# A change to a kernel

A Trainium2 kernel in Tile. Each change is traced through the code before it is run; then its result is given, and at the end why.

## The inputs

From the reference program:

~~~python
D_MODEL = 1024
BATCH = 1
SEQ = 512
DEPTH = 2
N_MIXERS = 2
N_HEADS = 4
QK_DIM = D_MODEL // (2 * N_HEADS)
V_DIM = D_MODEL // N_HEADS
CHUNK = 128
GATE_CAP = 15.0
CONV_WIDTH = 3
D_FF = 4 * D_MODEL
EPS = 1e-6
N_MLSTM_LAYERS = (DEPTH + 1) // 2
N_CONV_LAYERS = DEPTH // 2
QK_COLS = N_HEADS * QK_DIM
MLSTM_IN = 2 * QK_COLS + 2 * D_MODEL + 2 * N_HEADS
CONV_IN = 3 * D_MODEL
DEPTH_2 = 1
GRID_W = 64
CTX_LEN = 256
H_A = 8
KV_A = 2
G_A = H_A // KV_A
DH_A = 64
WINDOW = 128
BLOCK = 128
BAND = BLOCK + 2 * WINDOW
H_B = 8
NOPE_B = 64
ROPE_B = 32
V_B = 64
Q_RANK = 384
KV_RANK = 256
MLA_SCALE = (NOPE_B + ROPE_B) ** -0.5
W_QA = H_A * DH_A
W_KA = KV_A * DH_A
W_VA = KV_A * DH_A
IN_WIDTHS = (W_QA, W_KA, W_VA, Q_RANK, KV_RANK, ROPE_B)
IN_DIM = sum(IN_WIDTHS)
SPLIT_POINTS = tuple(int(v) for v in np.cumsum(IN_WIDTHS)[:-1])
MIX_DIM = H_A * DH_A + H_B * V_B
N_EXPERTS = 16
CAP_FACTOR = 2
D_FF_2 = 512
ROPE_BASE = 10000.0
_drawn_inputs = setup_inputs
def setup_inputs(seed=0):
    out = dict(first_inputs(seed))
    for name, value in second_inputs(seed + 1).items():
        if name != "x":
            out[name + "_2"] = value
    return out
def setup_inputs(seed=0):
    import zlib
    import numpy as np
    out = dict(_drawn_inputs(seed))
    spreads = {}
    factors = {'ctx_2': 7.424,
     'c_ctx_2': 3.073,
     'b_mod_2': 8.0,
     'norm_attn_2': 8.0,
     'norm_ffn_2': 8.0,
     'sink_2': 8.0,
     'q_norm_2': 8.0,
     'kv_norm_2': 8.0,
     'w_q_up_2': 6.826}
    for name, (base, spread) in spreads.items():
        noise = np.random.default_rng([zlib.crc32(name.encode()), seed]).standard_normal(out[name].shape)
        drawn = base * np.exp(spread * noise) if base else spread * noise
        out[name] = __import__('jax').numpy.asarray(drawn.astype(out[name].dtype))
    for name, factor in factors.items():
        out[name] = (out[name] * factor).astype(out[name].dtype)
    return out
~~~

## The kernel

This version passes the check below. Parts that the changes do not touch are left out, as marked.

~~~python
from contextlib import ExitStack
import numpy as np
import concourse.bass as bass
import concourse.tile as tile
from concourse import mybir
from concourse._compat import with_exitstack
F32 = mybir.dt.float32
F32R = mybir.dt.float32r
BF = mybir.dt.bfloat16
I32 = mybir.dt.int32
AF = mybir.ActivationFunctionType
OP = mybir.AluOpType
AX = mybir.AxisListType
PSUM = bass.MemoryType.PSUM
S = 512
D = 1024
KD = D // 128
NH = 4
DFF = 4 * D
EPS = 1e-6
NEG = -1e30
class Net:
    def __init__(self, ctx, tc, a):
        self.ctx, self.tc, self.nc, self.a = ctx, tc, tc.nc, a
        self.cst = ctx.enter_context(tc.tile_pool(name="cst", bufs=1))
        self.smp = ctx.enter_context(tc.tile_pool(name="smp", bufs=1))
# ... lines 27 to 30 left out
    def open_sb(self, name, bufs, side=None):
        g = self.tc.tile_pool(name=name, bufs=2, reuse_waits="tile", side=side)
        self.pools[name] = g
        pool = g.__enter__()
        for tag, n in bufs.items():
            self.tags[tag] = (pool, n)
    def open_ps(self, name, n):
        self.nps = n
        self.psn = name
        self.pools["ps"] = self.tc.tile_pool(name=name, bufs=n, space=PSUM, reuse_waits="tile")
        self.ps = self.pools["ps"].__enter__()
    def close(self, key):
        self.pools.pop(key).__exit__(None, None, None)
    def t(self, shape, dt=F32, tag="t"):
        self.n += 1
        pool, bufs = self.tags[tag]
        return pool.tile(shape, dt, name=f"{tag}{self.n}", tag=tag, bufs=bufs)
    def p(self, shape=(128, 512), dt=F32):
        self.n += 1
        return self.ps.tile(list(shape), dt, name=f"ps{self.n}", tag="ps", bufs=self.nps)
    def p2(self):
        self.n += 1
        return self.ps.tile([128, 1024], F32, name=f"pw{self.n}", tag="pw", bufs=2)
    def c(self, shape, dt=F32, name=None):
        self.n += 1
# ... lines 56 to 62 stand in the diff
            raw = self.t([128, k, n], tag="raw")
            nc.sync.dma_start(raw, src.rearrange("(k p) n -> p k n", p=128))
        out = []
        kk = min(k, 1024 // n)
        for k0 in range(0, k, kk):
            h = self.t([128, kk, n], F32R, tag=tags[0])
            lo = self.t([128, kk, n], F32R, tag=tags[1])
            nc.scalar.copy(h, raw[:, k0:k0 + kk])
            (eng or nc.vector).tensor_sub(lo, raw[:, k0:k0 + kk], h.bitcast(F32))
            out += [(h[:, j], lo[:, j]) for j in range(kk)]
        return out
    def mm3(self, out, st, mv, first, last):
        mm = self.nc.tensor.matmul
        mm(out, st[0], mv[0], start=first, stop=False)
        mm(out, st[0], mv[1], start=False, stop=False)
        mm(out, st[1], mv[0], start=False, stop=last)
    def split(self, src, g, n=S):
        nc = self.nc
        h = self.t([128, n], F32R, tag="op")
        lo = self.t([128, n], F32R, tag="op")
        if g is None:
            nc.scalar.copy(h, src)
            nc.vector.tensor_sub(lo, src, h.bitcast(F32))
        else:
            nc.scalar.activation(h, src, AF.Copy, scale=g)
            nc.vector.scalar_tensor_tensor(lo, src, g, h.bitcast(F32), op0=OP.mult, op1=OP.subtract)
        return h, lo
    def consts(self):
        nc, a = self.nc, self.a
        self.ident = self.c([128, 128], name="ident")
        nc.sync.dma_start(self.ident, a["k_ident"])
        self.identb = self.c([128, 128], BF, name="identb")
        nc.vector.tensor_copy(self.identb, self.ident)
        self.ones = self.c([128, 1], name="ones")
        nc.vector.memset(self.ones, 1.0)
# ... lines 98 to 100 left out
    def vectors(self):
# ... lines 102 to 117 left out
        nc.tensor.transpose(pv[:, 0:64], v1[0:64], self.ident[0:64, 0:64])
        nc.vector.tensor_copy(vc[:, 0:64], pv[:, 0:64])
        def rest():
            pv = self.p()
            nc.tensor.transpose(pv[:, 0:48], v3[0:48], self.ident[0:48, 0:48])
            nc.tensor.transpose(pv[:, 128:197], v2[0:69], self.ident[0:69, 0:69])
# ... lines 124 to 129 left out
    def rstd_cols(self, ms, w, scale):
        v = self.nc.vector
        s, y, q = (self.sm([128, w]) for _ in range(3))
        v.tensor_scalar(s, ms, scale, EPS, op0=OP.mult, op1=OP.add)
        if self.logs:
            self.nc.scalar.activation(y, ms, AF.Ln, scale=scale, bias=self.eps)
            self.nc.scalar.activation(y, y, AF.Exp, scale=-0.5)
            v.tensor_mul(q, y, y)
            v.scalar_tensor_tensor(q, q, -0.5, s, op0=OP.mult, op1=OP.mult)
            v.scalar_tensor_tensor(y, q, 1.5, y, op0=OP.add, op1=OP.mult)
            return y
        b = self.sm([128, w], I32)
        v.tensor_scalar(b, s.bitcast(I32), 1, None, op0=OP.logical_shift_right)
        v.tensor_scalar(y.bitcast(I32), b, -1.0, 1597463007.0, op0=OP.mult, op1=OP.add)
        for _ in range(3):
            v.tensor_mul(q, y, y)
            v.scalar_tensor_tensor(q, q, -0.5, s, op0=OP.mult, op1=OP.mult)
            v.scalar_tensor_tensor(y, q, 1.5, y, op0=OP.add, op1=OP.mult)
        return y
    HALF = (slice(0, 256), slice(256, 512))
    class Sumsq:
        def __init__(self, net, n=8):
# ... lines 152 to 158 stand in the diff
            i = self.cnt[lo]
            for h in range(lo, hi):
                self.cnt[h] += 1
# ... lines 162 to 168 stand in the diff
    def rstd(self, acc, d=D, n=4, copy=True):
        cols, pc = self.colsum(acc, d, n)
        return cols, self.bcast_rows(cols, n, copy, pc if n < 4 else None)
    def colsum(self, acc, d=D, n=4, fold=None):
        nc = self.nc
        pc = self.p()
        for c in range(n):
            nc.tensor.matmul(pc[:, c:c + 1], acc[:, c * 128:(c + 1) * 128], self.ones, start=True, stop=True)
        if fold is None:
            return self.rstd_cols(pc[:, :n], n, 1.0 / d), pc
        f, f2 = fold
        ms = self.sm([128, n])
        nc.vector.tensor_mul(ms, pc[:, :n], f2)
        cols = self.rstd_cols(ms, n, 1.0)
        nc.vector.tensor_mul(cols, cols, f)
        return cols, pc
    def factor(self, cols, power):
        v = self.nc.vector
        f, f2 = cols, self.sm([128, 4])
        if power == 2:
            f = self.sm([128, 4])
            v.tensor_mul(f, cols, cols)
        v.scalar_tensor_tensor(f2, f, 1.0 / D, f, op0=OP.mult, op1=OP.mult)
        return f, f2
    def bcast_rows(self, cols, n, copy=True, pb=None, tag="t"):
# ... lines 194 to 196 left out
        for c in range(n):
            nc.tensor.transpose(pb[:, o + c * 128:o + (c + 1) * 128], cols[:, c:c + 1].to_broadcast([128, 128]), self.ident)
        if not copy:
            return pb[:, o:o + n * 128]
        rb = self.t([128, n * 128], tag=tag)
        nc.scalar.copy(rb, pb[:, o:o + n * 128])
# ... lines 203 to 213 left out
    def start(self, first):
        nc, xt = self.nc, self.xt
        ops = []
        for k in range(KD):
            pt = self.p()
            for c in range(4):
                nc.tensor.transpose(pt[:, c * 128:(c + 1) * 128], xt[c, k // 4][:, (k % 4) * 128:(k % 4) * 128 + 128], self.ident)
            ops.append(self.split(pt, self.g(0, 0, k)))
            (nc.scalar.copy if k % 2 else nc.vector.tensor_copy)(self.x[:, k], pt)
            first(k, ops[k])
        ssq = self.sm([128, 8])
        for c in range(4):
            for h in range(2):
                sq = self.t([128, 512])
                nc.scalar.activation(sq, xt[c, h], AF.Square, accum_out=ssq[:, 2 * c + h:2 * c + h + 1])
        ss = self.sm([128, 4])
        sv = ssq.rearrange("p (c h) -> p c h", h=2)
        nc.vector.tensor_add(ss, sv[:, :, 0], sv[:, :, 1])
        return ops, self.rstd_cols(ss, 4, 1.0 / D)
    class Boundary:
        def __init__(self, net, mm, evac, y, ss, gpost, gnext=None, fold=None, squares=True):
            self.net, self.mm, self.evac, self.y, self.ss, self.gpost, self.gnext = net, mm, evac, y, ss, gpost, gnext
            self.fold = fold
            self.sq = [None] * KD if squares else None
            self.ops = [(net.t([128, S], F32R, tag="op"), net.t([128, S], F32R, tag="op")) for _ in range(KD)] if gnext else None
            self.acc = net.t([128, S], tag="acc") if squares else None
# ... lines 240 to 242 left out
        def colsum(self, hf):
            fold = self.fold and [f[:, 2 * hf:2 * hf + 2] for f in self.fold]
            self.c = self.net.colsum(self.ss.acc[:, self.net.HALF[hf]], n=2, fold=fold)
        def bcast(self):
            self.rb = self.net.bcast_rows(self.c[0], 2, False, self.c[1])
        def residual(self, hf, ks):
            net, nc = self.net, self.net.nc
            sl = net.HALF[hf]
            for k in ks:
                t = net.t([128, 256], tag="th")
                nc.vector.scalar_tensor_tensor(t, self.y[k][:, sl], self.gpost(k), self.rb, op0=OP.mult, op1=OP.mult)
                xk = net.x[:, k, sl]
                if self.ops is None:
                    (nc.vector if k % 2 else nc.gpsimd).tensor_add(xk, xk, t)
                else:
                    nc.vector.tensor_add(xk, xk, t)
                    h, lo = self.ops[k][0][:, sl], self.ops[k][1][:, sl]
                    nc.scalar.activation(h, xk, AF.Copy, scale=self.gnext(k))
# ... lines 261 to 266 left out
        def squares(self, hf, eng=None):
# ... lines 268 to 276 left out
    def boundary(self, mm, evac, y, ss, gpost, gnext, wnext, fold=None, late=False):
# ... lines 278 to 304 left out
        cols, _ = self.colsum(b.acc)
        return b.ops, ps, lambda: cols
    def boundary_out(self, mm, evac, y, ss, gpost, fill, fold):
# ... lines 308 to 325 left out
        ca, _ = self.colsum(b.acc[:, self.HALF[0]], n=2)
# ... lines 327 to 331 left out
    def gemm(self, p, wp, cs, ops, nk=KD, sl=None):
        for k in range(nk):
            o = ops[k] if sl is None else (ops[k][0][:, sl], ops[k][1][:, sl])
            self.mm3(p, (wp[k][0][:, cs], wp[k][1][:, cs]), o, k == 0, k == nk - 1)
    def mlstm(self):
# ... lines 337 to 345 left out
        ops, cols = self.start(first)
# ... lines 347 to 356 left out
        cs = self.cs = self.c([128, 2, KD], name="csilu")
# ... lines 358 to 367 left out
        nc.scalar.activation(z, z, AF.Tanh, scale=1.0 / 15.0, bias=bg15)
# ... lines 369 to 414 left out
        pc = self.p()
# ... lines 416 to 456 left out
        def values(h):
# ... lines 458 to 460 left out
            tokmajor(1024 + h * 256, lambda c, o: nc.scalar.activation(v[c // 2][:, c % 2, 0:256], o, AF.Copy,
                                                                       scale=cols[:, c:c + 1]))
            return v
        def gate_o(h):
            og = [self.t([128, 2, 256], tag="og") for _ in range(2)]
            tokmajor(2048 + h * 256, lambda c, o: nc.scalar.activation(og[c // 2][:, c % 2], o, AF.Sigmoid,
                                                                       scale=cols[:, c:c + 1]))
            return og
        def stage_b(h, P, qi, kw, v):
# ... lines 470 to 473 left out
            for c in range(4):
# ... lines 475 to 490 left out
                sq = self.t([128, 256])
# ... lines 492 to 503 left out
        def stage_c(h, num, comb, og):
            pT = [self.p() for _ in range(2)]
# ... lines 506 to 523 left out
    def out_proj(self, w, ops, gpost, gnext, wnext, fold=None):
        nc = self.nc
        y, ss = [], self.Sumsq(self)
# ... lines 527 to 548 left out
        return self.boundary(mm, evac, y, ss, gpost, gnext, wnext, fold, late=True)
    def mlp(self, l, ops, pu0, gpost, gnext, wnext, filler, fill=None):
# ... lines 551 to 555 left out
        ss = self.Sumsq(self)
        N = (slice(0, 128), slice(128, 256))
        def act(u, src):
            t = self.t([128, S])
            nc.scalar.activation(t, src, AF.Relu)
            sq = self.t([128, S])
            nc.scalar.activation(sq, t, AF.Square)
            h, lo = u
# ... lines 564 to 628 left out
    def conv(self, ops, pc0, cols):
# ... lines 630 to 633 left out
        for j in range(4):
            if j == 0:
                pc = pc0[0:2]
            else:
                wc = self.wpiece(w[:, D + j * 256:D + (j + 1) * 256], KD, 256)
                pc = [self.p() for _ in range(2)]
# ... lines 640 to 649 left out
            pbs = [self.p() for _ in range(2)]
            for hh in range(2):
                self.gemm(pbs[hh], wb, N[hh], ops)
            cx = []
            for hh in range(2):
                t1 = self.t([128, S])
                nc.scalar.copy(t1, pc[hh])
                nc.vector.tensor_mul(t1, t1, px[hh])
                cx.append(t1)
            if j == 0:
                fold = self.factor(cols(), 1)
                c2 = self.sm([128, 4])
                nc.vector.tensor_mul(c2, fold[0], fold[0])
                rb2 = self.bcast_rows(c2, 4, tag="rb")
            for hh in range(2):
# ... lines 665 to 670 left out
                nc.scalar.activation(yv, u[:, 0:S], AF.Copy, scale=self.wconv(0, kk))
                nc.vector.scalar_tensor_tensor(yv, u[:, 1:S + 1], self.wconv(1, kk), yv, op0=OP.mult, op1=OP.add)
                nc.vector.scalar_tensor_tensor(yv, u[:, 2:S + 2], self.wconv(2, kk), yv, op0=OP.mult, op1=OP.add)
# ... lines 674 to 676 left out
    def small_weights(self, src, k, n, pad, tag):
# ... lines 678 to 680 left out
        nc.sync.dma_start(raw[:, :, pad:], src.rearrange("(k p) n -> p k n", p=128))
        h = self.t([128, k, pad + n], F32R, tag=tag)
        lo = self.t([128, k, pad + n], F32R, tag=tag)
        nc.scalar.copy(h, raw)
        nc.vector.tensor_sub(lo, raw, h.bitcast(F32))
        return [(h[:, i], lo[:, i]) for i in range(k)]
    def block1(self):
# ... lines 688 to 691 left out
        self.open_sb("W", {"raw": 3, "wh": 4, "wl": 4}, side="right")
        self.open_sb("Q", {"op": 28, "t": 16, "th": 6, "acc": 2, "rb": 1})
# ... lines 694 to 699 left out
        self.cmask = self.t([128, 512], BF, tag="one1")
# ... lines 701 to 726 left out
        g = lambda l, n: (lambda k: self.g(l, n, k))
        wu, wc = a["w_mlp_up"], a["w_in_conv"][0]
        nx = self.out_proj(a["w_out_mlstm"][0], hops, g(0, 1), g(0, 2), [wu[0][:, 0:256], wu[0][:, 256:512]])
        self.close("P1")
        self.open_sb("P2", {"b4": 4, "u": 4})
        self.open_sb("R2", {"wkr": 2}, side="right")
        filler = self.mods()
        nx = self.mlp(0, *nx[:2], g(0, 3), g(1, 0), [wc[:, D:D + 256], wc[:, 2 * D:2 * D + 256]], filler)
        hops, fold = self.conv(*nx)
        nx = self.out_proj(a["w_out_conv"][0], hops, g(1, 1), g(1, 2), [wu[1][:, 0:256], wu[1][:, 256:512]], fold)
        return self.mlp(1, *nx[:2], g(1, 3), None, [], filler, self.ctx_gemms())
    def mods(self):
        nc, a = self.nc, self.a
# ... lines 740 to 747 stand in the diff
                nc.tensor.matmul(p[32 * i:32 * i + 32, 0:256], ones, a_, start=True, stop=True, tile_position=(0, 32 * i),
                                 skip_group_check=True)
            t = self.t([128, 256])
            nc.scalar.copy(t, p[:, 0:256])
            return t
        def columns(t, j, nv):
            p = self.p()
            for f in range(2):
                nc.tensor.transpose(p[:, f * 128:f * 128 + 128], t[:, f * 128:f * 128 + 128], self.ident)
            col = p[:, 0:256].rearrange("p (f i r) -> p f i r", f=2, i=4)[:, :, :, 0]
            if nv == 2:
                for jj in range(2):
                    nc.vector.tensor_copy(self.mod[:, 2 * j - 2 + 2 * jj:2 * j + 2 * jj], col[:, :, 2 * jj:2 * jj + 2])
            else:
                nc.vector.tensor_copy(self.mod[:, 2 * j - 6:2 * j + 2, 0].rearrange("p (i f) -> p f i", f=2), col)
        sums, t = [], None
        for j in range(24):
# ... lines 765 to 767 left out
            if nv == 2:
                acc = [pair[:, 0], pair[:, 1]]
            else:
                acc = [pair[:, len(sums) % 2]]
            sums += acc
            for hf in range(2):
                raw = self.t([128, 4, 256], tag="b4")
                nc.sync.dma_start(raw, a["w_mod_2"][0][hf * 512:(hf + 1) * 512, j * 256:(j + 1) * 256].rearrange("(k p) n -> p k n", p=128))
                for v in range(nv):
                    for k in range(4):
                        c = cs[:, v, hf * 4 + k:hf * 4 + k + 1]
                        if hf + k == 0:
                            o = nc.vector.tensor_scalar(acc[v], raw[:, k], c, None, op0=OP.mult)
                            if v == 0 and j % 2 == 0:
                                self.tc.keep_in_program_order(o)
                        else:
                            nc.vector.scalar_tensor_tensor(acc[v], raw[:, k], c, acc[v], op0=OP.mult, op1=OP.add)
# ... lines 785 to 793 left out
        nc.vector.tensor_add(self.mod, self.mod, self.vc[:, 128:176][:, :, None].to_broadcast([128, 48, 2]))
        self.A = self.c([128, 8, 3], name="modA")
        na, nf = self.vc[:, 88:96], self.vc[:, 96:104]
        for i, (sc, g) in enumerate(((self.mod[:, 8:16, 0], na), (self.mod[:, 8:16, 1], na), (self.mod[:, 32:40, 0], nf))):
            nc.vector.scalar_tensor_tensor(self.A[:, :, i], sc, 1.0, g, op0=OP.add, op1=OP.mult)
        ssq = self.sm([128, 4])
        cin = a["ctx_2"][0].rearrange("(c p) (h d) -> c h p d", p=128, h=2)
        xt = {}
        for c in range(2):
            for h in range(2):
                xt[c, h] = self.t([128, 512], tag="u")
                nc.sync.dma_start(xt[c, h], cin[c, h])
                sq = self.t([128, 512])
                nc.scalar.activation(sq, xt[c, h], AF.Square, accum_out=ssq[:, 2 * c + h:2 * c + h + 1])
        self.wkr = self.small_weights(a["w_in_2"][0][:, 1408:1440], KD, 32, 64, "wkr")
        ss = self.sm([128, 2])
        sv = ssq.rearrange("p (c h) -> p c h", h=2)
        nc.vector.tensor_add(ss, sv[:, :, 0], sv[:, :, 1])
        cols = self.rstd_cols(ss, 2, 1.0 / D)
# ... lines 813 to 818 left out
        for k2 in range(KD // 2):
            o = self.t([128, 2, 2, 256], F32R, tag="b4")
            pt = self.p()
            for i in range(2):
                k = k2 * 2 + i
                for c in range(2):
                    nc.tensor.transpose(pt[:, i * 256 + c * 128:i * 256 + c * 128 + 128],
                                        xt[c, k // 4][:, (k % 4) * 128:(k % 4) * 128 + 128], self.ident)
                pi = pt[:, i * 256:i * 256 + 256]
                A, sh = self.A[:, k, 1:2], self.mod[:, k, 1:2]
                t = self.t([128, 256], tag="th")
                nc.vector.tensor_scalar(t, pi, A, sh, op0=OP.mult, op1=OP.add)
                nc.scalar.copy(o[:, i, 0], t)
# ... lines 832 to 834 left out
    def lat_ops(self, cols, step):
        nc = self.nc
        rb = self.t([128, S], tag="rb")
        ops = [(self.t([128, S], F32R, tag="op"), self.t([128, S], F32R, tag="op")) for _ in range(KD)]
        pb = self.bcast_rows(cols[0], 2, False)
        for hf in range(2):
            sl = self.HALF[hf]
            nc.scalar.copy(rb[:, sl], pb)
            for k in range(KD):
                t = self.t([128, 256])
                nc.vector.scalar_tensor_tensor(t, self.x[:, k, sl], self.A[:, k, 0:1], rb[:, sl], op0=OP.mult, op1=OP.mult)
                h, lo = ops[k][0][:, sl], ops[k][1][:, sl]
# ... lines 847 to 853 left out
    def rope(self, src, ti, rows=slice(0, 128), add=True):
# ... lines 855 to 866 left out
    def ctx_gemms(self):
# ... lines 868 to 871 left out
        pc, pr, pk = (self.p() for _ in range(3))
# ... lines 873 to 882 left out
    def norm_ops(self, src, d, gcols, width, tag, out):
        nc = self.nc
        acc = None
        for s in src:
            sq = self.t([128, width])
            nc.scalar.activation(sq, s, AF.Square)
            if acc is None:
                acc = sq
# ... lines 891 to 893 left out
        cols, pc = self.colsum(acc, d, width // 128)
        yield
        rb = self.bcast_rows(cols, width // 128, False)
        for i, s in enumerate(src):
# ... lines 898 to 900 left out
            lo = self.t([128, width], F32R, tag=tag)
# ... lines 902 to 918 left out
    def attention_in(self, cols):
# ... lines 920 to 937 left out
        pl = [self.p() for _ in range(4)]
# ... lines 939 to 944 left out
        pc, pr, pk = self.pctx
# ... lines 946 to 1007 left out
    class Unit:
        def __init__(self, net, out, i, kts, values, scores, sink=None):
# ... lines 1010 to 1030 left out
        def norm(self):
# ... lines 1032 to 1035 left out
            ri = net.sm([128, 2])
# ... lines 1037 to 1039 left out
        def turn(self):
# ... lines 1041 to 1045 left out
            for gi, grp in enumerate(groups):
                pt = net.p()
# ... lines 1048 to 1054 left out
        def back(self):
# ... lines 1056 to 1060 left out
            for m, kt in enumerate(self.kts):
                for e in range(2):
                    nc.tensor.matmul(o[e * 64:e * 64 + 64], self.values(kt, e), self.PT[e, m], start=m == 0, stop=m == n - 1,
                                     tile_position=(0, e * 64), skip_group_check=True)
# ... lines 1065 to 1087 left out
    def wsub(self, src, k, hs, es, tags=("ws", "ws", "ws")):
# ... lines 1089 to 1093 left out
        def rest():
            h = self.t([128, k, n], F32R, tag=tags[1])
            lo = self.t([128, k, n], F32R, tag=tags[2])
# ... lines 1097 to 1101 left out
    def attention(self):
# ... lines 1103 to 1105 left out
        scale = 96 ** -0.5
# ... lines 1107 to 1127 left out
        def prep(pair):
            if pair % 2 == 0:
                wr = self.wsub(wq, 3, slice(pair * 2, pair * 2 + 4), rot)
# ... lines 1131 to 1133 left out
            if pair % 2 == 0:
                wr = wr()
# ... lines 1136 to 1142 left out
            self.gemm(pq, wn, slice(0, 128), self.cqn, 3)
            q[pair] = []
            for e in range(2):
# ... lines 1146 to 1149 left out
                nc.scalar.activation(qh[nope], pq[rows], AF.Copy, scale=scale)
                nc.vector.scalar_tensor_tensor(ql[nope], pq[rows], scale, qh[nope].bitcast(F32), op0=OP.mult, op1=OP.subtract)
                qr = self.t([96, S], tag="qr")
                nc.vector.tensor_add(qr[rot], rq[pair][0][Q], rq[pair][1][Q])
                nc.scalar.activation(qh[rot], qr[rot], AF.Copy, scale=scale)
                nc.vector.scalar_tensor_tensor(ql[rot], qr[rot], scale, qh[rot].bitcast(F32), op0=OP.mult, op1=OP.subtract)
# ... lines 1156 to 1158 left out
            self.gemm(pkc[:, 0:256], wkn, slice(0, 128), self.ckn_c, 2)
            self.gemm(pkl, wkn, slice(0, 128), self.ckn, 2)
            for e in range(2):
                rows = slice(e * 64, e * 64 + 64)
                kh, kl = kb[pair % 2][e]
                for src, sl in ((pkc[rows, 0:256], slice(0, 256)), (pkl[rows], slice(256, 768))):
                    nc.scalar.copy(kh[nope, sl], src)
                    nc.vector.tensor_sub(kl[nope, sl], src, kh[nope, sl].bitcast(F32))
# ... lines 1167 to 1204 left out
        def first_out():
            h, lo = (self.t([128, KD, 128], F32R, tag=tag) for tag in ("ha", "la"))
            src = a["w_out_2"][0][:, 0:128].rearrange("(h k p) n -> h p k n", h=2, p=128)
            for i in range(2):
                raw = self.t([128, 4, 128])
                nc.sync.dma_start(raw, src[i])
                sl = slice(4 * i, 4 * i + 4)
                nc.scalar.copy(h[:, sl], raw)
                nc.vector.tensor_sub(lo[:, sl], raw, h[:, sl].bitcast(F32))
            self.wo = [(h[:, i], lo[:, i]) for i in range(KD)]
# ... lines 1215 to 1220 left out
                units[n - 1].norm()
            for f in extra.get(n, ()):
                f()
            if 0 <= n - lag < len(units):
                units[n - lag].turn()
            if n - lag - 1 >= 0:
                units[n - lag - 1].back()
        return [units[4 * j + 3].out["ops"] for j in range(8)]
    def attention_out(self, oops):
        nc, a = self.nc, self.a
        w = a["w_out_2"][0]
        cs = [slice(0, 128)] + [slice(128 + 256 * j, min(384 + 256 * j, D)) for j in range(4)]
        piece = lambda j: self.wpiece(w[:, cs[j]], KD, cs[j].stop - cs[j].start)
# ... lines 1234 to 1251 stand in the diff
            self.gemm(p, wps[j], slice(c0, c0 + 128), oops)
            if k == 1:
                pw = self.p()
                for i in range(KD):
                    nc.tensor.matmul(pw[:, 0:16], self.mod[:, 24 + i, 0:1].to_broadcast([128, 128]), wr[:, i],
                                     start=i == 0, stop=i == KD - 1)
# ... lines 1258 to 1290 stand in the diff
        self.mv = self.t([128, 4, 8, 6], F32R, tag="mv")
        nc.gpsimd.tensor_copy(self.mv[:, :, :, 0:2], self.tok[:, S:S + 4][:, :, None, None].to_broadcast([128, 4, 8, 2]))
# ... lines 1293 to 1327 stand in the diff
        self.onehots(0)
        for pr in range(2):
            self.slots(pr)
            self.fetch(pr)
    def onehots(self, q):
        self.oh[q] = [self.t([128, 256], F32R, tag="oh") for _ in range(4)]
        for c in range(4):
            self.nc.vector.tensor_tensor(
                self.oh[q][c].rearrange("p (e s) -> p e s", s=64),
                self.tok[:, 1:65][:, None, :].to_broadcast([128, 4, 64]),
                self.rank[:, c, 4 * q:4 * q + 4][:, :, None].to_broadcast([128, 4, 64]), op=OP.is_equal)
    def slots(self, pr):
# ... lines 1340 to 1350 left out
    def fetch(self, pr):
        self.g[pr] = self.t([128, D], tag="wl")
        self.nc.gpsimd.indirect_dma_start(out=self.g[pr], out_offset=None, in_=self.h2d,
                                          in_offset=bass.IndirectOffsetOnAxis(ap=self.slot[pr][2], axis=0))
    def moe_loads(self):
# ... lines 1356 to 1359 left out
        cols = lambda pr, dh: [v(wd, e)[:, :, dh * 512:dh * 512 + 512] for e in (2 * pr, 2 * pr + 1)]
        for pr in range(8):
            src = rows(wg, 0)
            if pr == 7:
                src += cols(6, 0) + cols(6, 1) + rows(wg, 1) + rows(wu, 0) + rows(wu, 1)
            else:
                src += rows(wg, 1)
                for hf in range(2):
                    src += rows(wu, hf) + (cols(pr - 1, hf) if pr else [])
            for ap in src:
# ... lines 1370 to 1377 left out
    def moe(self, loads, out):
        nc, a = self.nc, self.a
        def feed(pr):
            xs = self.t([128, KD, 128], tag="xs")
            g = self.g.pop(pr)
            for hf in range(2):
                p = self.p()
                for j in range(4):
                    k = hf * 4 + j
                    nc.tensor.transpose(p[:, j * 128:(j + 1) * 128], g[:, k * 128:(k + 1) * 128], self.ident)
                for j in range(4):
                    k = hf * 4 + j
                    A, sh, pk = self.A[:, k, 2:3], self.mod[:, 24 + k, 0:1], p[:, j * 128:(j + 1) * 128]
                    if j % 2:
                        nc.scalar.activation(xs[:, k], pk, AF.Identity, scale=A, bias=sh)
                    else:
                        nc.vector.tensor_scalar(xs[:, k], pk, A, sh, op0=OP.mult, op1=OP.add)
                yield xs
        def scatter(dh, ys, oT):
            for k in range(dh * 4, dh * 4 + 4):
# ... lines 1398 to 1401 left out
                nc.vector.scalar_tensor_tensor(self.x[:, k], p, self.mod[:, 40 + k, 0:1], self.x[:, k], op0=OP.mult, op1=OP.add)
        def third(aT, r, n=512):
            py = self.p()[:, 0:n]
            for f in range(4):
                for e in range(2):
                    nc.tensor.matmul(py[e * 64:e * 64 + 64], aT[:, f, e * 64:e * 64 + 64], r[e][:, f], start=f == 0, stop=f == 3,
                                     tile_position=(0, e * 64))
            return py
        def down(aT, val):
            py = third(aT, [next(loads) for e in range(2)])
            h = self.t([128, 512], F32R, tag="ys")
            lo = self.t([128, 512], F32R, tag="ys")
            nc.scalar.activation(h, py, AF.Copy, scale=val)
            nc.vector.scalar_tensor_tensor(lo, py, val, h.bitcast(F32), op0=OP.mult, op1=OP.subtract)
            return h, lo
# ... lines 1417 to 1420 left out
        def half(p, hf):
            r = [next(loads) for e in range(2)]
            for k in range(hf * 4, hf * 4 + 4):
                for e in range(2):
                    nc.tensor.matmul(p[e * 64:e * 64 + 64], xs[:, k, e * 64:e * 64 + 64], r[e][:, k % 4], start=k == 0, stop=k == 7,
                                     tile_position=(0, e * 64))
        def inner(sg):
            pt = self.p()
            for f in range(4):
                nc.tensor.transpose(pt[:, f * 128:(f + 1) * 128], sg[:, f * 128:(f + 1) * 128], self.ident)
            aT = self.t([128, 4, 128])
# ... lines 1432 to 1436 left out
        for pr in range(8):
# ... lines 1438 to 1441 left out
            if pr:
                aT = inner(sg)
# ... lines 1444 to 1448 left out
            if pr == 7:
                X = [self.p() for _ in range(4)]
                for c in range(4):
                    tokens(X[c], 0, c)
# ... lines 1453 to 1455 left out
            for hf in range(2):
# ... lines 1457 to 1459 left out
                if 0 < pr < 7:
                    ys.append(down(aT, val))
# ... lines 1462 to 1465 left out
            if pr == 6:
                nf, gf = self.t([128, D], tag="wh"), self.t([128, D], tag="wh")
                nc.scalar.dma_start(nf, a["norm_final_2"].partition_broadcast(128))
                for hf in range(2):
                    p = self.p()
                    for j in range(4):
                        nc.tensor.transpose(p[:, j * 128:(j + 1) * 128],
                                            self.mod[:, 40 + 4 * hf + j, 0:1].to_broadcast([128, 128]), self.ident)
                    nc.scalar.copy(gf[:, hf * 512:hf * 512 + 512], p)
            num, val, _ = self.slot[pr]
            oT = self.t([128, S], F32R, tag="aT")
            nc.vector.tensor_scalar(oT, self.tok[:, 0:S], num, None, op0=OP.is_equal)
# ... lines 1478 to 1483 left out
        aT = inner(sg)
        nc.scalar.activation(self.sm([128, 1]), sg[:, 0:1], AF.Sqrt, scale=0.0)
        res = [self.t([128, D], tag=tag) for tag in ("la", "wl", "wl", "wl")]
        ssq = self.sm([128, 16])
        X += [self.p() for _ in range(2)]
        for c in range(2):
            tokens(X[4 + c], 1, c)
        for j in range(4):
            py = third(aT, next(loads).rearrange("p e f n -> e p f n"), 256)
            y = self.t([128, 256])
            nc.vector.scalar_tensor_tensor(y, py, val, gf[:, j * 256:j * 256 + 256], op0=OP.mult, op1=OP.mult)
            h, lo = self.t([128, 256], F32R, tag="ys"), self.t([128, 256], F32R, tag="ys")
            nc.scalar.copy(h, y)
            nc.vector.tensor_sub(lo, y, h.bitcast(F32))
            if j == 2:
                X += [self.p() for _ in range(2)]
                for c in range(2, 4):
                    tokens(X[4 + c], 1, c)
            sl = slice((j % 2) * 256, (j % 2) * 256 + 256)
            for c in range(4):
                Xc = X[j // 2 * 4 + c][:, sl]
                nc.tensor.matmul(Xc, oT[:, c * 128:(c + 1) * 128], h, start=False, stop=False, skip_group_check=True)
                nc.tensor.matmul(Xc, oT[:, c * 128:(c + 1) * 128], lo, start=False, stop=True, skip_group_check=True)
                sq = self.t([128, 256])
                nc.scalar.activation(sq, Xc, AF.Square, accum_out=ssq[:, c * 4 + j:c * 4 + j + 1])
            if j == 1:
                for c in range(4):
                    nc.vector.tensor_mul(res[c][:, 0:512], X[c], nf[:, 0:512])
        ss, cols = self.sm([128, 4]), self.sm([128, 4])
        nc.vector.reduce_sum(ss, ssq.rearrange("p (c j) -> p c j", j=4), axis=AX.X)
        nc.scalar.activation(cols, ss, AF.Sqrt, scale=1.0 / D, bias=self.eps)
        nc.vector.reciprocal(cols, cols)
        o = out[0].rearrange("(c p) d -> c p d", p=128)
        for c in range(4):
            nc.scalar.activation(res[c][:, 0:512], res[c][:, 0:512], AF.Copy, scale=cols[:, c:c + 1])
            nc.vector.scalar_tensor_tensor(res[c][:, 512:1024], X[4 + c], cols[:, c:c + 1], nf[:, 512:1024], op0=OP.mult, op1=OP.mult)
            (nc.sync, nc.scalar)[c % 2].dma_start(o[c], res[c])
    def block2(self, cols, out):
# ... lines 1522 to 1526 left out
        self.close("R2")
        self.close("W")
        self.open_sb("W0", {"ha": 1, "la": 1}, side="right")
        self.open_sb("A1", {"cq": 6, "ws": 5, "qr": 1}, side="right")
        self.open_sb("A2", {"b3b": 4, "vB": 1, "kb": 4}, side="right")
        oops = self.attention()
        self.close("ps")
        self.close("A2")
        self.close("A1")
        self.close("K2")
        self.open_ps("ps3", 8)
        nm, mz = 10, 2
        self.open_sb("W2", {"wh": 3, "wl": 3}, side="right")
# ... lines 1540 to 1546 stand in the diff
        self.open_sb("R1", {"mx": 1})
# ... lines 1548 to 1554 stand in the diff
            yield from pre
            yield from loads
        self.moe(chain(), out)
def host_consts():
    k = {"k_ident": np.eye(128, dtype=np.float32)}
    s, l = np.arange(128)[:, None], np.arange(128)[None, :]
    k["k_cmask"] = np.tile(np.where(s <= l, 0.0, -NEG).astype(np.float32), (1, 4))
    t = np.arange(S, dtype=np.float32)
    k["k_tok"] = np.concatenate([np.tile(t, (128, 1)), t.reshape(4, 128).T], axis=1)
    q, b = np.arange(128)[:, None], np.arange(128)[None, :]
    k["k_wmask"] = np.concatenate([np.where(b >= q, 0.0, NEG), np.zeros((128, 128)), np.where(b <= q, 0.0, NEG)], axis=1).astype(np.float32)
    t = np.arange(S)
    rows, cols = t // 64, t % 64
# ... lines 1568 to 1585 left out
    net = Net(ctx, tc, aps)
# ... lines 1587 to 1589 left out
def kernel(**inputs):
# ... lines 1591 to 1594 left out
    for name, v in [(n, inputs[n]) for n in IN] + list(host_consts().items()):
        v = np.ascontiguousarray(v)
        arrays[f"in_{name}_dram"] = v
        aps[name] = nc.dram_tensor(f"in_{name}_dram", v.shape, mybir.dt.from_np(v.dtype), kind="ExternalInput").ap()
    out = nc.dram_tensor("out_0_dram", (1, S, D), F32, kind="ExternalOutput").ap()
# ... lines 1600 to 1603 left out
~~~

## The check

Each version is built for the chip and then run in the instruction-level simulator with its race detector on. The run must end, and the outputs must be finite and agree with the reference within bounds. A version can fail by a data race, a semaphore race, a deadlock, NaN or inf, wrong values, a read of memory that it has not written, or a refusal by the build. The simulator fills memory that was never written with NaN and refuses most reads of bytes that still belong to an earlier tile. Tile gives a tile its slot at its first write; tiles of one tag take their slots in the order in which the code first writes them, while other ready work may be reordered; a deadlock over slots is found when the kernel is built.

## Change 1, to the kernel above

~~~diff
--- before.py
+++ after.py
@@ -56,7 +56,7 @@
         return self.cst.tile(shape, dt, name=name or f"c{self.n}")
     def sm(self, shape, dt=F32):
         self.n += 1
-        return self.smp.tile(shape, dt, name=f"sm{self.n}", tag=f"sm{shape[-1]}", bufs=16 if shape[-1] <= 2 else 2 if shape[-1] == 64 else 8)
+        return self.smp.tile(shape, dt, name=f"sm{self.n}", tag=f"sm{shape[-1]}", bufs=16 if shape[-1] <= 2 else 3 if shape[-1] == 64 else 8)
     def wpiece(self, src, k, n, tags=("wh", "wl"), eng=None, raw=None):
         nc = self.nc
         if raw is None:
@@ -152,7 +152,7 @@
             self.net, self.n = net, n
             self.acc = net.t([128, S], tag="acc")
             self.cnt = [0, 0]
-        def add(self, src, sl=slice(0, S)):
+        def add(self, src, sl=slice(0, S), tag="th"):
             net, nc = self.net, self.net.nc
             o = self.acc[:, sl]
             lo, hi = sl.start // 256, sl.stop // 256
@@ -162,7 +162,7 @@
             if i == 0:
                 nc.scalar.activation(o, src, AF.Square)
                 return
-            sq = net.t([128, S]) if lo + 2 == hi else net.t([128, 256], tag="th")
+            sq = net.t([128, S]) if lo + 2 == hi else net.t([128, 256], tag=tag)
             nc.scalar.activation(sq, src, AF.Square)
             eng = nc.vector if i >= self.n - 2 or lo + 2 != hi else nc.gpsimd
             eng.tensor_add(o, o, sq)
@@ -740,8 +740,7 @@
         cs = self.cs
         self.mod = self.c([128, 48, 2], name="modc")
         nc.vector.memset(self.mod, 0.0)
-        ones = self.c([128, 32], name="ones32")
-        nc.gpsimd.memset(ones, 1.0)
+        ones = self.ones.to_broadcast([128, 32])
         def rows(acc):
             p = self.p()
             for i, a_ in enumerate(acc):
@@ -1234,18 +1233,22 @@
         wps = [self.wo, piece(1)]
         wr = self.t([128, KD, 16], tag="wr")
         nc.sync.dma_start(wr, a["w_router_2"][0].rearrange("(k p) e -> p k e", p=128))
-        wa = self.t([128, KD, 16], tag="wr")
-        nc.gpsimd.tensor_tensor(wa, wr, self.A[:, :, 2][:, :, None].to_broadcast([128, KD, 16]), op=OP.mult)
+        wa = self.t([128, KD, 32], tag="op")
+        nc.gpsimd.memset(wa, 0.0)
+        nc.gpsimd.tensor_tensor(wa[:, :, 0:16], wr, self.A[:, :, 2][:, :, None].to_broadcast([128, KD, 16]), op=OP.mult)
         pl = self.p()
         shw = self.sm([128, 16])
         ss = self.Sumsq(self)
-        def stats(k):
-            for c in range(4):
-                nc.tensor.matmul(pl[:, c * 16:c * 16 + 16], self.x[:, k, c * 128:c * 128 + 128], wa[:, k], start=k + c == 0,
-                                 stop=k == KD - 1 and c == 3, skip_group_check=True)
-        for k in range(KD):
+        def stats(k, cs=range(4)):
+            for c in cs:
+                nc.tensor.matmul(pl[32 * c:32 * c + 32, 0:128], wa[:, k], self.x[:, k, c * 128:c * 128 + 128], start=k == 0,
+                                 stop=k == KD - 1, tile_position=(0, 32 * c), skip_group_check=True)
+        def update(k, p, sl):
+            xk = self.x[:, k, sl]
+            nc.vector.scalar_tensor_tensor(xk, p, self.mod[:, 16 + k, 0:1], xk, op0=OP.mult, op1=OP.add)
+        for k in range(5):
             j = (k + 1) // 2
-            if k % 2 == 0 and j + 2 < 5:
+            if k % 2 == 0:
                 wps.append(piece(j + 2))
             p = self.p()
             c0 = k * 128 - cs[j].start
@@ -1258,33 +1261,103 @@
                 nc.vector.tensor_copy(shw, pw[:, 0:16])
             if k:
                 stats(k - 1)
-            nc.vector.scalar_tensor_tensor(self.x[:, k], p, self.mod[:, 16 + k, 0:1], self.x[:, k], op0=OP.mult, op1=OP.add)
+            update(k, p, slice(0, S))
             ss.add(self.x[:, k])
-        stats(KD - 1)
-        cols, _ = self.colsum(ss.acc)
-        lg = self.sm([128, 64])
-        for c in range(4):
-            nc.vector.scalar_tensor_tensor(lg[:, c * 16:c * 16 + 16], pl[:, c * 16:c * 16 + 16], cols[:, c:c + 1], shw,
+        self.lg = self.sm([128, 64]).rearrange("p (c e) -> p c e", c=4)
+        self.cols = self.sm([128, 4])
+        self.shw = shw
+        self.pl = pl
+        last = {}
+        for hf in range(2):
+            sl = self.HALF[hf]
+            for k in range(5, KD):
+                j = (k + 1) // 2
+                p = self.p()
+                c0 = k * 128 - cs[j].start
+                self.gemm(p[:, 0:256], wps[j], slice(c0, c0 + 128), oops, sl=sl)
+                if hf == 0:
+                    stats(k - 1, range(4) if k == 5 else (0, 1))
+                elif k == 5:
+                    stats(KD - 1, (0, 1))
+                    self.rstd_half(0, ss.acc, last[0])
+                else:
+                    stats(k - 1, (2, 3))
+                    if k == 6:
+                        self.softmax_half(0, "op")
+                update(k, p[:, 0:256], sl)
+                if k < KD - 1:
+                    ss.add(self.x[:, k, sl], sl, "op")
+                else:
+                    last[hf] = self.t([128, 256], tag="op")
+                    nc.scalar.activation(last[hf], self.x[:, k, sl], AF.Square)
+        self.affinity_half(0, "op")
+        self.h2d = self.tc.dram_tile([S, D], F32, name="h2d")
+        self.stage_half(0, ("ha", "la"))
+        stats(KD - 1, (2, 3))
+        self.rstd_half(1, ss.acc, last[1])
+    def rstd_half(self, hf, acc, last):
+        nc = self.nc
+        pc = self.p()
+        for i in range(2):
+            c = 2 * hf + i
+            nc.tensor.matmul(pc[:, i:i + 1], acc[:, c * 128:(c + 1) * 128], self.ones, start=True, stop=False)
+            nc.tensor.matmul(pc[:, i:i + 1], last[:, i * 128:(i + 1) * 128], self.ones, start=False, stop=True)
+        y = self.rstd_cols(pc[:, 0:2], 2, 1.0 / D)
+        nc.vector.tensor_copy(self.cols[:, 2 * hf:2 * hf + 2], y)
+    def softmax_half(self, hf, tag):
+        nc = self.nc
+        lT = self.t([128, 128], tag=tag)
+        sp = slice(64 * hf, 64 * hf + 64)
+        nc.scalar.copy(lT[sp], self.pl[sp, 0:128])
+        pt = self.p()
+        nc.tensor.transpose(pt[:, 0:64], lT[sp], self.ident[sp, sp])
+        lg = self.lg[:, 2 * hf:2 * hf + 2]
+        for i in range(2):
+            nc.vector.scalar_tensor_tensor(lg[:, i], pt[:, 32 * i:32 * i + 16], self.cols[:, 2 * hf + i:2 * hf + i + 1], self.shw,
                                            op0=OP.mult, op1=OP.add)
-        return cols, lg.rearrange("p (c e) -> p c e", c=4)
-    def route(self, cols, lg):
+        mx = self.sm([128, 2])
+        nc.vector.reduce_max(mx, lg, axis=AX.X)
+        nc.vector.tensor_tensor(lg, lg, mx[:, :, None].to_broadcast([128, 2, 16]), op=OP.subtract)
+        nc.scalar.activation(lg, lg, AF.Exp)
+        sm = self.sm([128, 2])
+        nc.vector.reduce_sum(sm, lg, axis=AX.X)
+        ri = self.sm([128, 2])
+        nc.vector.reciprocal(ri, sm)
+        nc.vector.tensor_tensor(lg, lg, ri[:, :, None].to_broadcast([128, 2, 16]), op=OP.mult)
+    def affinity_half(self, hf, tag):
+        nc = self.nc
+        pT = self.p()
+        for i in range(2):
+            nc.tensor.transpose(pT[0:16, i * 128:(i + 1) * 128], self.lg[:, 2 * hf + i], self.ident)
+        wk = self.t([16, 256], tag=tag)
+        nc.vector.tensor_copy(wk, pT[0:16, 0:256])
+        top = self.top[hf] = self.sm([16, 64])
+        for r in range(8):
+            v = top[:, 8 * r:8 * r + 8]
+            nc.vector.max(v, wk)
+            if r < 7:
+                nw = self.t([16, 256], tag=tag)
+                nc.vector.match_replace(out=nw, in_to_replace=v, in_values=wk, imm_value=-1.0)
+                wk = nw
+    def stage_half(self, hf, tags):
+        nc = self.nc
+        hd = self.h2d.rearrange("(c p) d -> c p d", p=128)
+        for i in range(2):
+            c = 2 * hf + i
+            t = self.t([128, D], tag=tags[i])
+            for h in range(2):
+                p = self.p()
+                for j in range(4):
+                    nc.tensor.transpose(p[:, j * 128:(j + 1) * 128], self.x[:, h * 4 + j, c * 128:(c + 1) * 128], self.ident)
+                nc.scalar.activation(t[:, h * 512:h * 512 + 512], p, AF.Copy, scale=self.cols[:, c:c + 1])
+            nc.scalar.dma_start(hd[c], t)
+    def route(self):
         nc, a = self.nc, self.a
+        lg = self.lg
         self.tok = self.t([128, S + 4], tag="tok")
         nc.scalar.dma_start(self.tok, a["k_tok"])
-        mx = self.sm([128, 4])
-        nc.vector.reduce_max(mx, lg, axis=AX.X)
-        nc.vector.tensor_tensor(lg, lg, mx[:, :, None].to_broadcast([128, 4, 16]), op=OP.subtract)
-        nc.scalar.activation(lg, lg, AF.Exp)
-        sm = self.sm([128, 4])
-        nc.vector.reduce_sum(sm, lg, axis=AX.X)
-        ri = self.sm([128, 4])
-        nc.vector.reciprocal(ri, sm)
-        nc.vector.tensor_tensor(lg, lg, ri[:, :, None].to_broadcast([128, 4, 16]), op=OP.mult)
-        pT = self.p()
-        for c in range(4):
-            nc.tensor.transpose(pT[0:16, c * 128:(c + 1) * 128], lg[:, c], self.ident)
-        aT = self.t([16, S], tag="aT")
-        nc.vector.tensor_copy(aT, pT[0:16])
+        self.softmax_half(1, "t")
+        self.affinity_half(1, "aT")
         tri = self.t([128, 2, 128], BF, tag="tri")
         nc.gpsimd.memset(tri[:, 1], 1.0)
         nc.vector.tensor_scalar(tri[:, 0], self.tok[:, 0:128], self.tok[:, S:S + 1], None, op0=OP.is_ge)
@@ -1293,35 +1366,29 @@
         l4 = lg.rearrange("p c (q e) -> p c q e", e=2)
         nc.gpsimd.tensor_copy(self.mv[:, :, :, 2:6:2], l4)
         nc.gpsimd.tensor_sub(self.mv[:, :, :, 3:6:2], l4, self.mv[:, :, :, 2:6:2].bitcast(F32))
-        self.h2d = self.tc.dram_tile([S, D], F32, name="h2d")
-        hd = self.h2d.rearrange("(c p) d -> c p d", p=128)
-        for c in range(4):
-            t = self.t([128, D], tag="wh" if c else "ha")
-            for hf in range(2):
-                p = self.p()
-                for j in range(4):
-                    nc.tensor.transpose(p[:, j * 128:(j + 1) * 128], self.x[:, hf * 4 + j, c * 128:(c + 1) * 128], self.ident)
-                nc.scalar.activation(t[:, hf * 512:hf * 512 + 512], p, AF.Copy, scale=cols[:, c:c + 1])
-            nc.scalar.dma_start(hd[c], t)
-        wk = aT
-        for r in range(8):
-            v = self.sm([16, 8])
-            nc.vector.max(v, wk)
-            nw = self.t([16, S], tag="aT")
-            nc.vector.match_replace(out=nw, in_to_replace=v, in_values=wk, imm_value=-1.0)
-            wk = nw
+        self.stage_half(1, ("wh", "wh"))
+        m = self.top[0]
+        nc.vector.tensor_tensor(m, m, self.top[1][:, ::-1], op=OP.max)
+        th = self.sm([16, 1])
+        nc.vector.tensor_reduce(th, m, axis=AX.X, op=OP.min)
         pT = self.p()
-        for c in range(4):
-            nc.tensor.transpose(pT[:, c * 16:c * 16 + 16], wk[:, c * 128:(c + 1) * 128], self.ident[0:16, 0:16])
-        sel = self.t([128, 4, 16], BF, tag="sel")
-        nc.vector.tensor_scalar(sel, pT[:, 0:64].rearrange("p (c e) -> p c e", c=4), 0.0, None, op0=OP.is_lt)
-        pp = self.p()[:, 0:64].rearrange("p (c e) -> p c e", c=4)
+        nc.tensor.transpose(pT[:, 0:16], th.to_broadcast([16, 128]), self.ident[0:16, 0:16])
+        sel = self.t([128, 4, 2, 16], BF, tag="sel")
+        T = pT[:, 0:16][:, None, :].to_broadcast([128, 4, 16])
+        nc.vector.tensor_tensor(sel[:, :, 0], lg, T, op=OP.is_gt)
+        nc.vector.tensor_tensor(sel[:, :, 1], lg, T, op=OP.is_equal)
+        pp = self.p()[:, 0:128].rearrange("p (c s e) -> p c s e", c=4, s=2)
         nc.tensor.matmul(pp, tri[:, 0], sel, start=True, stop=False, skip_group_check=True)
         for c in range(3):
-            nc.tensor.matmul(pp[:, c + 1:], tri[:, 1], sel[:, c:c + 1].to_broadcast([128, 3 - c, 16]), start=False, stop=c == 2,
+            nc.tensor.matmul(pp[:, c + 1:], tri[:, 1], sel[:, c:c + 1].to_broadcast([128, 3 - c, 2, 16]), start=False, stop=False,
                              skip_group_check=True)
+        for c in range(4):
+            nc.tensor.matmul(pp[:, :, 1], tri[:, 1], sel[:, c:c + 1, 0].to_broadcast([128, 4, 16]), start=False, stop=c == 3,
+                             skip_group_check=True)
+        both = self.t([128, 4, 2, 16])
+        nc.vector.tensor_mul(both, pp, sel)
         rank = self.t([128, 4, 16], tag="rank")
-        nc.vector.tensor_mul(rank, pp, sel)
+        nc.vector.tensor_add(rank, both[:, :, 0], both[:, :, 1])
         self.rank = rank
         self.oh, self.slot, self.g = {}, {}, {}
         self.slots_all = self.c([128, 8, 8], name="slots")
@@ -1540,7 +1607,8 @@
         self.open_sb("W3", {"raw": 2}, side="right")
         self.open_sb("M", {"mw": nm}, side="right")
         self.open_sb("K3", {"t": 2, "acc": 1, "wr": 2})
-        logits = self.attention_out(oops)
+        self.top = {}
+        self.attention_out(oops)
         self.close("K3")
         self.close("K1")
         self.open_sb("R0", {"t": 4, "aT": 2, "sel": 1, "tri": 1, "rank": 1, "mv": 1, "tok": 1, "mz": mz, "oh": 8, "xs": 2})
@@ -1548,7 +1616,7 @@
         self.mwtags = ["mw"] * 7 + ["mx"] + ["mw"] * (nm - 7) + ["raw"] * 2 + ["mz"] * mz + (["mw"] * nm + ["raw"] * 2 + ["mz"] * mz) * 10
         loads = self.moe_loads()
         pre = [next(loads) for _ in range(nm + 3 + mz)]
-        self.route(*logits)
+        self.route()
         self.close("R1")
         self.open_sb("R3", {"ys": 4})
         def chain():
~~~

### Trace

1. Hunks, in the diff's order.
- `sm`: tag `sm64` goes from 2 to 3 slots.
- `Sumsq.add`: a `tag` argument for the half-width `sq` tile.
- `mods`: `ones32` replaced by `self.ones.to_broadcast([128, 32])` as the stationary operand.
- `attention_out`: `wa` becomes `[128, KD, 32]` on tag `op`. `stats` writes PSUM `pl[32c:32c+32, 0:128]`. k = 5..7 run per half. New `self.lg`, `self.cols`, `last`, and the DRAM tile `h2d` is created earlier.
- New helpers `rstd_half`, `softmax_half`, `affinity_half`, `stage_half`: tags `ps`, `op`, `t`, `aT`, `ha`, `la`, `wh`, `sm2`, `sm64`.
- `route`: the threshold `th` comes from two top-64 lists. `sel` and `pp` double in width, and `both` is new on tag `t`.
- `block2`: `self.top = {}` and new call signatures.

2. `sm64` count. The live tiles are `self.lg` `[128, 64]`, `top[0]` and `top[1]` `[16, 64]`. All three are read around the `max` with `self.top[1][:, ::-1]`, so three slots are needed and three are given. In `mods`, `self.ones` is set to 1.0 in `consts`, and a step-0 column view gives 32 columns of ones in fp32 SBUF, a legal stationary shape of K = 128, M = 32.

3. `wa` and `stats`. GpSimd memsets all 1 KiB of `wa` per partition, then writes columns 0:16 on the same partitions, SBUF only. Do four `start=k == 0` matmuls in one bank erase each other? The Trainium skill, PSUM — Partial Sum Buffer, states that the first matmul clears bits only on the quadrants it writes, and that different column tiles may share a bank. Chunk c owns quadrant c, so the groups are independent. Coverage for c = 0,1: k = 0..3 (first loop), 4 (hf 0, k 5, `range(4)`), 5, 6, then 7 at hf 1, k 5. For c = 2,3: 0..4, 5 and 6 at hf 1, k 6 and 7, then 7 in the tail. Each `stats(k)` follows the `update` of the same columns. All eight terms arrive once, in order.

4. Weight pieces. `wps` starts with pieces 0 and 1, and k = 0, 2, 4 append 2, 3, 4. With j = 3, 3, 4 for k = 5, 6, 7, c0 is 640−640 = 0, 768−640 = 128, 896−896 = 0. `wh` and `wl` have 3 slots. Pieces 1–3 take 2 tiles each (kk = 4) and piece 4 (n = 128, kk = 8) takes one. Piece 3's first tile waits on piece 2's first, freed by the k = 4 gemm; its second takes the slot of piece 2's second; piece 4 takes the slot of piece 2's first or later. In the second loop pieces 3 and 4 are live together: 2 + 1 = 3, an exact fit.

5. Sum of squares. `cnt` reaches 5 in the first loop, and k = 5, 6 add per half through `op` tiles. k = 7 goes to `last[hf]`. `rstd_half` sums `acc` with `start=True` and `last` with `start=False` per column, and column 0's group ends before column 1's `start` clears the bits, so its data stands. `acc` (K3) is last read in `rstd_half(1)`, inside `attention_out`, before `close("K3")`.

6. PSUM slots, 8 on `ps3`. Does holding `pl` into `route` block the ring? Allocations: `pl`, five `p`, `pw`, three `p` for hf 0, then `p`, `pc`, `p`, `pt`, `p`, `pT`, four staging tiles, `pc`. `pl` is live throughout and every other tile is released after one or two readers, so at most a few are live at once. Slots come from the free pool at first write; the passing code already needed this, allocating `pl`, eight `p` and `pw` while `pl` stayed open. No cycle forms.

7. Mid-group read of `pl`. `nc.scalar.copy(lT[sp], self.pl[sp, 0:128])` at hf 0 reads partitions 0:64 while quadrants 2 and 3 still accumulate. It follows `stats(KD - 1, (0, 1))`, so its own groups are stopped, and the quadrants differ from those TensorE still writes. Rows 16:32 of each quadrant are written as zeros through the memset columns, so no unwritten PSUM is read.

8. `softmax_half`. The transpose takes `lT[sp]` `[64, 128]` with `ident[sp, sp]`, a 64×64 identity on the same partitions, into `pt[:, 0:64]`. Column 32i+e is chunk 2hf+i, expert e, matching `pt[:, 32 * i:32 * i + 16]`. `self.cols` for the half is written by `rstd_half` beforehand. One PSUM tensor input, the rest SBUF from partition 0. The hf 1 transpose reads rows 64:128; its PE neighbour `pc` is another tile.

9. Tag `op`, 28 slots in pool Q as `block1` opens it. `oops` may hold 16 if its tag is `op`; those lines are left out. Added live tiles are `wa`, `last[0]`, `last[1]`, `lT`, one `sq` and two `wk`, at most 7, giving 23. `wa` is released after the tail `stats`. The close of pool Q is not among the printed lines, and `t` is re-pointed to K3, so its lifetime here is not settled by the text.

10. Staging tags. `ha` and `la` have one 4 KiB slot each, holding `self.wo`, last read by the k = 0 gemm; `[128, D]` fp32 is 4 KiB. `la` is taken again in `moe` after the `h2d` store frees it. `stage_half(1, ("wh", "wh"))` uses two of three `wh` slots after the hf 1 gemms. Chunks 0,1 of `x` are final after hf 0, chunks 2,3 after hf 1. All four `hd[c]` are written before `fetch` reads the DRAM tile.

11. Threshold. Capacity is 2·512/16 = 64. Eight rounds of `max` give descending lists a and b of 64. The set of max(a_i, b_(63−i)) is the top 64 of the union, so its minimum is the 64th largest. The Trainium skill, VectorE: DVE Perf Modes, allows a step of −1; only the second input is reversed, and the in-place `m` is elementwise. Both inputs start at partition 0. `th` passes through copies and fp32 transposes, so `is_equal` against `lg` compares the same values.

12. Ranks. `pp` is 128 fp32 columns. The first matmul writes all of them with `start=True` as an inclusive prefix count within a chunk; the three c-loop matmuls add earlier chunks' totals. The last four add the total `is_gt` count to `pp[:, :, 1]`, a strided output of 64 elements matching the `[128, 4, 16]` moving view. With 63 tokens above the threshold, those get ranks 1..63 and the equal token gets 64. Further ties rank above 64 and miss `tok[:, 1:65]`. Counts stay below 512 in fp32, and `sel` is 0/1 in bf16. The order differs from before, but `onehots` needs only distinct ranks. `both` (512 B) fits tag `t`.

13. Space. `sm64` grows 256 B, `sel` 128 B, `ones32` frees 128 B; `aT` keeps its `[128, S]` size from `oT`. The total cannot be formed.

14. Weighing. No fault follows from the printed lines. The riskiest new access is the ScalarE read of `pl[0:64]` between accumulating matmuls in the same bank; it follows the matmuls with `stop=k == KD - 1` in `stats(KD - 1, (0, 1))` and reads other quadrants than those still accumulating. Possible but unshown: space, the lifetime of `op`, and builder acceptance of the reversed view. The version is expected to pass.

Verdict before the run: it passes the check (chance of passing: 66 in 100).

### Result

The version passed the check. It also gave the right result on a Trainium2 chip.

## Why change 1 passed

A near version read memory that it had not written, or went out of bounds:

~~~text
RuntimeError: Attempt to read data for psum tensor ps2469_13286 (id: 575) accessed memory that's potentially conflicting with
  - pw2433_13107 (line 53, id: 563)
~~~

From that version to this one:

~~~diff
--- before.py
+++ after.py
@@ -1234,6 +1234,7 @@
         wr = self.t([128, KD, 16], tag="wr")
         nc.sync.dma_start(wr, a["w_router_2"][0].rearrange("(k p) e -> p k e", p=128))
-        wa = self.t([128, KD, 16], tag="wr")
-        nc.gpsimd.tensor_tensor(wa, wr, self.A[:, :, 2][:, :, None].to_broadcast([128, KD, 16]), op=OP.mult)
+        wa = self.t([128, KD, 32], tag="op")
+        nc.gpsimd.memset(wa, 0.0)
+        nc.gpsimd.tensor_tensor(wa[:, :, 0:16], wr, self.A[:, :, 2][:, :, None].to_broadcast([128, KD, 16]), op=OP.mult)
         pl = self.p()
         shw = self.sm([128, 16])
@@ -1241,5 +1242,5 @@
         def stats(k, cs=range(4)):
             for c in cs:
-                nc.tensor.matmul(pl[32 * c:32 * c + 16, 0:128], wa[:, k], self.x[:, k, c * 128:c * 128 + 128], start=k == 0,
+                nc.tensor.matmul(pl[32 * c:32 * c + 32, 0:128], wa[:, k], self.x[:, k, c * 128:c * 128 + 128], start=k == 0,
                                  stop=k == KD - 1, tile_position=(0, 32 * c), skip_group_check=True)
         def update(k, p, sl):
~~~

The exposed place is the ScalarE read in `softmax_half`: `nc.scalar.copy(lT[sp], self.pl[sp, 0:128])` takes 64 whole partitions, two quadrants of 32, while the router has only 16 experts. The read is covered because `wa` is `[128, KD, 32]`, `nc.gpsimd.memset(wa, 0.0)` zeroes columns 16:32, and `stats` writes `pl[32 * c:32 * c + 32, 0:128]`. Every partition of each quadrant is therefore written, rows 16:32 with zeros.

The near version kept `wa` at 16 columns and wrote `pl[32 * c:32 * c + 16, 0:128]`. Partitions 16:32 and 48:64 of `pl` were never written, yet the copy for hf 0 reads 0:64. The message names a `ps` tile, `ps2469_13286`, whose bytes still belong to `pw2433_13107`, a tile of `p2`. The `ps` tile is likely `pl` and the reader likely that copy; the message names neither.

The deciding rule is the check's: most reads of bytes that still belong to an earlier tile are refused. The Trainium skill, PSUM — Partial Sum Buffer, agrees that a first matmul clears status bits only and that unwritten partitions keep their old data. The near version on a chip: not run.

The trace in hindsight. Step 7 decided it: the zeroed columns of `wa` fill rows 16:32 of each quadrant, the very read that failed in the near version; step 3 closed the four groups sharing the bank. Step 14 named that read as riskiest but cited the stop flag and quadrant split, not the padding. Step 6 holds in "released after one or two readers": `pt` is read by two `scalar_tensor_tensor` calls, each staging `p` by one copy, and `pc` by `tensor_scalar` and, only when `self.logs` is set, by the `Ln` activation as well. Step 4 is false in its order of slots: with three `wh` slots, piece 1 and the first tile of piece 2 fill them, so piece 2's second tile and piece 3's first take the slots that piece 1 frees at the k = 2 gemm, piece 3's second waits on piece 2's first, and piece 4 waits on piece 2's second; the exact fit of 2 + 1 = 3 in the second loop stands. Steps 9 and 13 rested on left-out lines. The result settles space, the lifetime of `op`, and the reversed view.

To carry over. When a matmul output is packed into PSUM quadrants and a later copy reads whole quadrants, compare the partitions the matmul writes with the partitions read; a stationary operand narrower than 32 columns leaves the rest unwritten by that matmul, so they can still hold an earlier tile's bytes.
